# A change to a kernel

A Trainium2 kernel in raw Bass. Each change is traced through the code before it is run; then its result is given, and at the end why.

## The inputs

From the reference program:

~~~python
D_MODEL = 1024
BATCH = 1
SEQ = 512
DEPTH = 2
PLE_DIM = 256
HEAD_DIM = 64
SB_WIDTH = D_MODEL // 4
SB_HEADS = SB_WIDTH // HEAD_DIM
MLA_WIDTH = D_MODEL // 2
MLA_HEADS = MLA_WIDTH // HEAD_DIM
MLA_NOPE_DIM = 64
MLA_ROPE_DIM = 32
MLA_V_DIM = HEAD_DIM
MLA_Q_RANK = 384
MLA_KV_RANK = 256
CONV_WIDTH = D_MODEL // 4
CONV_K = 3
MIX_WIDTH = SB_WIDTH + MLA_WIDTH + CONV_WIDTH
IN_SIZES = (SB_WIDTH, SB_WIDTH, SB_WIDTH,
            MLA_Q_RANK, MLA_KV_RANK, MLA_ROPE_DIM,
            CONV_WIDTH, CONV_WIDTH, CONV_WIDTH)
IN_WIDTH = sum(IN_SIZES)
D_FF = 2816
Q_BLOCK = 128
ROPE_BASE = 10000.0
EPS = 1e-6
NEG_INF = -1e30
DEPTH_2 = 1
POOL_WINDOWS = (2, 4, 8, 16)
POOL_GROUPS = len(POOL_WINDOWS)
POOL_WIDTH = D_MODEL // 2
POOL_GROUP_DIM = POOL_WIDTH // POOL_GROUPS
RNN_WIDTH = D_MODEL
RNN_HEADS = 16
RNN_HEAD_DIM = RNN_WIDTH // RNN_HEADS
RNN_CONV = 4
LRU_C = 8.0
D_FF_2 = 3 * D_MODEL
FFN_CONV = 3
N_BRANCH = 2
RMS_EPS = 1e-6
IN_POOL = POOL_WIDTH
def setup_inputs(seed=0):
    out = dict(first_inputs(seed))
    for name, value in second_inputs(seed + 1).items():
        if name != "x":
            out[name + "_2"] = value
    return out
def setup_inputs(seed=0):
    import zlib
    import numpy as np
    out = dict(_drawn_inputs(seed))
    spreads = {}
    factors = {'g_mla_q': 7.43,
     'g_mla_kv': 4.621,
     'g_ffn2_post': 2.736,
     'g_ple_pre': 3.691,
     'g_mix_post_2': 2.882,
     'pool_scale_2': 3.359,
     'b_rg_gates_2': 50.554,
     'g_ffn_post_2': 3.14,
     'ffn_conv_b_2': 8.0,
     'g_ple_gate_2': 8.0,
     'g_ple_post_2': 6.029,
     'conv_b_2': 3.296}
    for name, (base, spread) in spreads.items():
        noise = np.random.default_rng([zlib.crc32(name.encode()), seed]).standard_normal(out[name].shape)
        drawn = base * np.exp(spread * noise) if base else spread * noise
        out[name] = __import__('jax').numpy.asarray(drawn.astype(out[name].dtype))
    for name, factor in factors.items():
        out[name] = (out[name] * factor).astype(out[name].dtype)
    return out
~~~

## The kernel

This version passes the check below. Parts that the changes do not touch are left out, as marked.

~~~python
from contextlib import ExitStack
import numpy as np
import concourse.bass as bass
from concourse import mybir
F32 = mybir.dt.float32
F32R = mybir.dt.float32r
BF16 = mybir.dt.bfloat16
I32 = mybir.dt.int32
ACT = mybir.ActivationFunctionType
ALU = mybir.AluOpType
AXX = mybir.AxisListType.X
P = 128
T = 512
# ... lines 14 to 16 left out
LAYERS = 2
FF = 2816
FF2 = 3072
# ... lines 20 to 23 left out
UNIT = 1024
# ... lines 25 to 27 left out
ROPE = 32
QK = HD + ROPE
# ... lines 30 to 32 left out
POOL_WINDOWS = (2, 4, 8, 16)
NEG_INF = -1e30
ROPE_BASE = 10000.0
# ... lines 36 to 43 stand in the diff
QUARTERS = {"b11": (0, 0), "sum": (0, 0), "b22": (1, 1), "b21": (1, 0), "third": (0, 1)}
ADDED = {"sum": (0, 1), "third": (1, 1)}
SPLIT_OF = ("b11", "sum", "sum", "b21", "third", "b22", "sum")
# ... lines 47 to 50 left out
    def done(self, *events):
        self.count += self.step
        for event in events:
            assert self.table.get(event, self.count) == self.count, event
            self.table[event] = self.count
        return self.handle, self.step
    def at(self, *event):
        return self.handle, self.table[event] if self.counted else 1
# ... lines 59 to 66 left out
def param_rows():
# ... lines 68 to 70 left out
    second = [[("g_mix_pre_2", 8), ("g_mix_post_2", 8), ("pool_scale_2", 4), ("conv_w_2", 32),
               ("conv_b_2", 8), ("b_rg_gates_2", 16), ("lru_lambda_2", 8), ("g_ffn_pre_2", 8)],
              [("g_ffn_post_2", 8), ("ffn_conv_w_2", 72), ("ffn_conv_b_2", 24), ("g_ple_gate_2", 8),
               ("g_ple_post_2", 8)]]
    return layer, second
# ... lines 76 to 82 stand in the diff
        for s, kind in enumerate(STAGES):
            if kind == "ffn":
# ... lines 85 to 94 left out
    def rows(self, name, layer, first, k, col, width):
        source = self.a[name][layer, first:first + k * P, col:col + width]
        return source.rearrange("(k p) n -> p k n", p=P), (k, width)
    def heads(self, name, layer, first, width, lo, hi):
# ... lines 99 to 110 stand in the diff
            for kp in range(4):
                self.add((s, "gu", g, kp), self.rows(gate, l, kp * 256, 2, g * 256, 256),
# ... lines 113 to 117 left out
        for no, (col, width) in enumerate(((512, 512), (1024, 512), (1440, 512), (1952, 256), (0, 512))):
# ... lines 119 to 149 left out
    def first(self, s):
# ... lines 151 to 158 left out
    def tiles(self):
        own = {u: NSPLIT + i for s in range(len(STAGES)) for i, u in enumerate(self.held(s))}
        own.update({u: 2 * NSPLIT + i for s in (4, 8) for i, u in enumerate(self.first(s)[:2])})
        tile, before, last, ring = [], [], {}, 0
        for u in range(len(self.units)):
            t = own.get(u, ring % NSPLIT)
            ring += u not in own
            tile.append(t)
            before.append(last.get(t))
# ... lines 168 to 174 stand in the diff
        def load(key, parts, slot, stage=None):
            order.append((key, parts, slot, held_by.get(slot), stage))
            slot_of[key], held_by[slot] = slot, key
        for u, parts in enumerate(self.units):
            name = names[u]
            s = name[0]
# ... lines 181 to 187 stand in the diff
                for q in QUARTERS:
# ... lines 189 to 202 left out
def build_program(nc, a, out):
    with ExitStack() as ctx:
# ... lines 205 to 212 left out
        def at(name, shape, dt, offset):
            return nc.alloc_sbuf_tensor_at(name, shape, dt, offset=int(offset))
        def sb(name, shape, dt=F32):
            size = 4
            for n in shape[1:]:
                size *= n
            return at(name, shape, dt, take(size))
# ... lines 220 to 227 left out
        R = sb("R", [P, T])
        RP = sb("RP", [P, T])
        g_at = cursor[0]
        G = [sb(f"G{i}", [P, T]) for i in range(2)]
        U = [sb(f"U{i}", [P, T]) for i in range(2)]
        posi = at("posi", [P, T], I32, g_at)
        ang, turns = U
        rope_at = take(4 * KB)
# ... lines 236 to 238 left out
        par = sb("par", [P, 2 * 75 + 92 + 120])
        first_gains = sb("first_gains", [P, DC])
        eps = sb("eps", [P, 1])
        tiny = sb("tiny", [P, 1])
# ... lines 243 to 253 stand in the diff
        ntri = consts[:, 3 * P:4 * P]
# ... lines 255 to 260 left out
        cosT = at("cosT", [P, T], F32, rope_at)
# ... lines 262 to 272 stand in the diff
        SL = hid_tile("SL", [P, 4, 4, HALF], 64, F32R)
# ... lines 274 to 299 left out
        PTOK = hid_tile("PTOK", [P, 2, T], 44)
# ... lines 301 to 328 left out
        PH = hid_tile("PH", [P, TC, T], 88, F32R)
# ... lines 330 to 336 stand in the diff
        high = sem("s_weights_high")
        low = sem("s_weights_low")
        pe = sem("s_tensor")
        act = sem("s_scalar")
        vec = sem("s_vector")
        pool = sem("s_gpsimd")
        added = {q: sem(f"s_weights_added_{q}", 16) for q in ADDED}
# ... lines 344 to 353 left out
        stored = sem("s_stored", 16)
# ... lines 355 to 361 stand in the diff
        first_row = 0
# ... lines 363 to 366 left out
        for part in second_rows:
# ... lines 368 to 385 left out
        def col2(name, n):
            return par[:, cs[name] + n:cs[name] + n + 1]
        def groups(s):
# ... lines 389 to 394 stand in the diff
            return tile[:].rearrange("p (c t) -> p c t", c=2)
# ... lines 396 to 406 left out
        def raw_of(u):
            if u in product_of:
                s, g, ph = product_of[u]
# ... lines 410 to 422 left out
        def third(bank):
            return ps[bank][:].rearrange("p (u c) -> p u c", u=2)
# ... lines 425 to 434 left out
        def split_high(e, u):
            n = W.size(u)
            if u not in product_of:
                e.wait_ge(*landed[raw_of(u)].at(u))
            else:
                s, g, ph = product_of[u]
                if ph in (1, 4):
                    e.wait_ge(*added[SPLIT_OF[ph]].at(s, g))
                elif ph in (2, 6):
                    e.wait_ge(*vec.at("weight_sum", s, g, ph))
                else:
                    e.wait_ge(*quarter_landed(s, g, SPLIT_OF[ph]))
            tiles_free(e, u)
            e.activation(WH[tile_of[u]][:, 0:n], raw[raw_of(u)][:, 0:n], ACT.Copy).then_inc(*high.done((u,)))
        def split_low(e, u):
            n = W.size(u)
            e.wait_ge(*high.at(u))
            e.tensor_tensor(WL[tile_of[u]][:, 0:n], raw[raw_of(u)][:, 0:n], WH[tile_of[u]][:, 0:n].bitcast(F32),
                            ALU.subtract).then_inc(*low.done((u,)))
# ... lines 454 to 458 left out
        MIX_AHEAD = {s: [W[s, "in", no, kp] for no in range(1, 5) for kp in range(4)] +
# ... lines 460 to 463 left out
        STEPS = MLA_HEADS // 2 * TC
# ... lines 465 to 476 left out
        def sync_program(e):
            for key, parts, slot, earlier, stage in loads:
# ... lines 479 to 484 left out
                for source, shape in parts:
# ... lines 486 to 488 left out
                    k, width = shape
# ... lines 490 to 606 left out
        def tensor_group(e, s, name, units, cols, banks, free, after={}, early=None):
# ... lines 608 to 681 left out
        def group_banks(g):
            return range(4) if g % 2 == 0 else range(4, DC)
# ... lines 684 to 691 left out
        def tensor_first_rows(e, units, operand, ready, free, banks=range(DC)):
# ... lines 693 to 721 left out
        def tensor_last_rows(e, s, units, operand, ready, free, banks=range(DC)):
# ... lines 723 to 725 left out
            for h in range(2):
                order = ([(k, b) for k in held for b in range(4)] + [(k, b) for b in range(4, DC) for k in held]
                         if h == 0 else [(k, b) for b in range(DC) for k in held])
                for k, b in order:
                    u = units[k]
                    if h == 0 and b == 0:
                        e.wait_ge(*low.at(u))
# ... lines 733 to 744 left out
                        tensor_first_squares(e, s)
# ... lines 746 to 752 stand in the diff
        def tensor_seven(e, s, g):
            x, y, z = group_banks(g)[:3]
            x_free, _, z_free, _ = group_free(s, g - 2)
# ... lines 756 to 766 left out
            for ph, (bank, opens, operand, waits) in enumerate(products):
                u = W[s, "seven", g, ph]
                e.wait_ge(*low.at(u))
# ... lines 770 to 776 left out
                last.then_inc(*pe.done(("seven", s, g, ph), ("unit", u)))
        def tensor_ffn(e, s):
            n_groups = groups(s)
            def cols(i, j):
                first = (i % 2) * 512 + j * 256 + (i // 2) * P
                return slice(first, first + P)
            tensor_first_group(e, s, "gate_up0", cols, rows_free(s - 1) if s else [[]] * 4)
            for g in range(1, n_groups):
                if g > 1:
# ... lines 786 to 801 stand in the diff
                             [*group_banks(n_groups), *group_banks(n_groups - 1)])
# ... lines 803 to 806 left out
        def tensor_embeddings(e, s, c, first_bank, free):
            u = W[s, "proj", c]
            e.wait_ge(*low.at(u))
            e.wait_ge(*vec.at("tokens_low", s))
            for i in range(4):
                b = first_bank + i
                for wait in free[i]:
# ... lines 814 to 828 left out
            tensor_group(e, s, "gate", [W[s, "gate", 0, kp] for kp in range(4)], wide, range(4),
                         [[act.at("embedding", s, b)] for b in range(4)], {(3, 1, 0): both_squares})
# ... lines 831 to 883 left out
        def tensor_mix(e, s):
# ... lines 885 to 888 left out
            def keys_rope():
                e.wait_ge(*vec.at("rope_weights", s, DC - 1))
                e.wait_ge(*act.at("x_scale", s))
                for kc in range(DC):
                    rows = slice(kc % 4 * ROPE, kc % 4 * ROPE + ROPE)
# ... lines 894 to 919 left out
            free = [[act.at("lat_exp", s, STEPS - 1, h)] for h in range(2)]
# ... lines 921 to 1178 left out
        def scalar_x_scale(e, s):
            e.wait_ge(*pe.at("x_squares", s))
            inverse_root(e, R[:], ps[7][:], D, "x_scale", s)
        def scalar_x_sum_high(e, s):
            e.wait_ge(*vec.at("x_sum", s))
            e.activation(two(XSH), TZ[:, :, part(0)], ACT.Copy).then_inc(*act.done(("x_sum_high", s)))
# ... lines 1185 to 1299 left out
        def scalar_first_high(e, u, c, *event):
            e.activation(WH[tile_of[u]][:, c], raw[raw_of(u)][:, c], ACT.Copy).then_inc(*high.done(event))
        def scalar_first_input(e, n, columns, *halves):
            e.activation(HH[:, n, columns], X[:, n, columns], ACT.Copy, scale=pre_gain(0, n)).then_inc(*act.done(
                *[("h_high", 0, h, n) for h in halves]))
        def scalar_masks(e):
            e.wait_ge(*consts_in.at("consts"))
            e.wait_ge(*pe.at("warm"))
            for i, c0 in enumerate((0, 5 * P, 6 * P)):
                e.activation(masks[:, i, :], consts[:, c0:c0 + P], ACT.Copy).then_inc(*act.done(("masks", i)))
            e.wait_ge(*act.at("masks", 2))
            e.activation(round_ones[:], ones, ACT.Copy).then_inc(*act.done(("round_ones",)))
        def scalar_tables(e):
            for name, table in (("sin", sinT), ("cos", cosT)):
# ... lines 1314 to 1320 stand in the diff
                e.activation(HF[:, (n + 4) % DC, :], X[:, n, :], ACT.Copy, scale=pre_gain(s, n)).then_inc(*act.done(
# ... lines 1322 to 1327 left out
        def scalar_sum_high(e, s, i):
            e.wait_ge(*vec.at("input_sum", s, i))
            if s == 0 and i == 0:
                e.wait_ge(*low.at(FIRST - 1))
            e.activation(SH[:, i, :, :], SF[:, i, :, :], ACT.Copy).then_inc(*act.done(("input_high", s, i)))
        def scalar_copy(e, s, g, name, ph, bank, target, *waits):
            e.wait_ge(*pe.at("seven", s, g, ph))
            for wait in waits:
                e.wait_ge(*wait)
            e.activation(target, third(bank), ACT.Copy).then_inc(*act.done((name, s, g)))
        def scalar_silu(e, s, g, j):
            e.wait_ge(*vec.at("evacuated", s, g, 2 * j))
# ... lines 1340 to 1358 stand in the diff
                scalar_full(e, s, *range(5))
            scalar_full(e, s, 5)
            split_high(e, ahead[1])
# ... lines 1362 to 1402 stand in the diff
                    scalar_hidden_high(e, s, 1)
# ... lines 1404 to 1453 stand in the diff
            e.wait_ge(*tokens_in.at("tokens", s))
            if s == LAST:
                e.wait_ge(*pe.at("unit", W[s - 1, "down", 15]))
            e.activation(token_high(s)[:], tokens[:], ACT.Copy).then_inc(*act.done(("tokens_high", s)))
        def scalar_sigmoid(e, s, n, columns, event):
            e.wait_ge(*vec.at("gated", *event[1:]))
            e.activation(Y[:, n, columns], Y[:, n, columns], ACT.Sigmoid).then_inc(*act.done(event))
        def scalar_ple(e, s):
# ... lines 1462 to 1467 left out
            def wide_square(n):
# ... lines 1469 to 1471 left out
                e.activation(SQ_WIDE[1 - n % 2][:] if n else U[0][:], Y[:, n, :], ACT.Square).then_inc(*act.done(
# ... lines 1473 to 1525 left out
        def scalar_mix(e, s):
            ahead = list(MIX_AHEAD[s])
# ... lines 1528 to 1556 left out
        def scalar_attention(e, s):
# ... lines 1558 to 1565 left out
            def q_nope(b):
                e.wait_ge(*pe.at("q_nope", s, b))
                for q in range(2):
                    e.activation(QM[0:HD, 2 * b + q, :], ps[b][q * HD:(q + 1) * HD, :], ACT.Copy,
                                 scale=QK ** -0.5).then_inc(*act.done(("q_nope", s, b) if q else ("q_nope", s, b, 0)))
# ... lines 1571 to 1774 left out
        def stt(e, o, in0, scalar, in1, op0, op1):
            return e.scalar_tensor_tensor(out=o, in0=in0, scalar=scalar, in1=in1, op0=op0, op1=op1)
# ... lines 1777 to 1815 left out
        def vector_tables(e):
            e.wait_ge(*pos_in.at("positions"))
            e.tensor_copy(ang[:], posi[:]).then_inc(*vec.done(("angle", 0)))
            e.wait_ge(*consts_in.at("consts"))
            e.wait_ge(*vec.at("angle", 0))
            e.tensor_scalar(ang[:], ang[:], inv, None, ALU.mult).then_inc(*vec.done(("angle",)))
            for name, t, quarter in (("sin", sinT, 0.0), ("cos", cosT, 0.25)):
                e.wait_ge(*(vec.at("angle") if name == "sin" else vec.at("sin")))
                e.tensor_scalar(turns[:], ang[:], 1.0 / TWO_PI, quarter, ALU.mult, ALU.add).then_inc(*vec.done((name, 0)))
                e.wait_ge(*vec.at(name, 0))
                e.tensor_scalar(turns[:], turns[:], MAGIC, MAGIC, ALU.add, ALU.subtract).then_inc(*vec.done((name, 1)))
                e.wait_ge(*vec.at(name, 1))
                stt(e, t[:], turns[:], -C1, ang[:], ALU.mult, ALU.add).then_inc(*vec.done((name, 2)))
                for i, c in enumerate((-C2, -C3)):
                    e.wait_ge(*vec.at(name, 2 + i))
                    stt(e, t[:], turns[:], c, t[:], ALU.mult, ALU.add).then_inc(*vec.done((name, 3 + i)))
                e.wait_ge(*vec.at(name, 4))
                e.tensor_scalar(t[:], t[:], quarter * TWO_PI, 3.1415925, ALU.add, ALU.min).then_inc(*vec.done((name, 5)))
                e.wait_ge(*vec.at(name, 5))
                e.tensor_scalar(t[:], t[:], -3.1415925, None, ALU.max).then_inc(*vec.done((name,)))
# ... lines 1836 to 1854 left out
        def vector_x_sum_low(e, s):
            e.wait_ge(*act.at("x_sum_high", s))
            e.tensor_tensor(two(XSL), TZ[:, :, part(0)], two(XSH).bitcast(F32), ALU.subtract).then_inc(*vec.done(
                ("x_sum_low", s)))
# ... lines 1859 to 1896 left out
        def vector_end(e, s):
# ... lines 1898 to 1940 left out
        def vector_tokens(e, s, tokens):
            e.wait_ge(*act.at("tokens_high", s))
            e.tensor_tensor(token_low(s)[:], tokens[:], token_high(s)[:].bitcast(F32), ALU.subtract).then_inc(*vec.done(
                ("tokens_low", s)))
        def scaled(e, o, bank, s, *event):
            return e.tensor_tensor(o, ps[bank][:], R[:], ALU.mult).then_inc(*vec.done(event))
# ... lines 1947 to 1966 left out
        def vector_sum_low(e, s, i):
            e.wait_ge(*act.at("input_high", s, i))
# ... lines 1969 to 1975 stand in the diff
            target = raw_quarter(s, g, "sum")
            e.tensor_tensor(target[:], target[:], raw_quarter(s, g, other)[:], ALU.add).then_inc(*vec.done(
                ("weight_sum", s, g, ph)))
        def vector_gate_scale(e, s, g, j):
            e.wait_ge(*pe.at(f"gate_up{g}", s, 2 * j))
            scaled(e, G[j][:], group_banks(g)[2 * j], s, "evacuated", s, g, 2 * j)
# ... lines 1982 to 1996 stand in the diff
                e.wait_ge(*act.at("c21", s, g))
                e.wait_ge(*vec.at("c22", s, g))
# ... lines 1999 to 2017 stand in the diff
            vector_sums(e, s, True)
            vector_variance(e, s)
            e.wait_ge(*act.at("x_scale", s))
# ... lines 2021 to 2026 stand in the diff
                vector_tokens(e, s + 1, PTOK)
# ... lines 2028 to 2031 left out
            for i in range(3):
                split_low(e, after_seven(s, 1, i))
                if i < 2:
# ... lines 2035 to 2052 stand in the diff
                split_low(e, after_seven(s, g, 0))
                if g == last:
# ... lines 2055 to 2058 left out
                    vector_hidden_low(e, s, 1)
                vector_weight_sum(e, s, g + 1, 2)
# ... lines 2061 to 2139 stand in the diff
                ("gated", *event)))
        def vector_gated(e, s, n, columns, gate, *events):
            e.wait_ge(*act.at("gate", *gate))
            e.tensor_tensor(Y[:, n, columns], Y[:, n, columns], E[:, n, columns], ALU.mult).then_inc(*vec.done(*events))
        def vector_ple(e, s):
# ... lines 2145 to 2155 left out
            e.wait_ge(*act.at("x_scale", s))
# ... lines 2157 to 2267 left out
        def vector_mix(e, s):
            ahead = list(MIX_AHEAD[s])
# ... lines 2270 to 2361 left out
            e.tensor_tensor(CV[:, 4 + j, :], CV[:, 4 + j, :], CV[:, j, :], ALU.mult).then_inc(*vec.done(("conv", s, j)))
# ... lines 2363 to 2512 left out
        def vector_mix2(e, s):
# ... lines 2514 to 2670 left out
            fetch(4)
# ... lines 2672 to 2684 stand in the diff
            for s, kind in enumerate(STAGES):
                if s in SEVEN:
# ... lines 2687 to 2707 left out
        def gpsimd_mix2(e, s):
            for g in range(4):
                width = POOL_WINDOWS[g]
# ... lines 2711 to 2734 left out
        def _(e):
            sync_program(e)
        @block.scalar
        def _(e):
            scalar_program(e)
        @block.vector
        def _(e):
            vector_program(e)
        @block.gpsimd
        def _(e):
            gpsimd_program(e)
        @block.tensor
        def _(e):
# ... lines 2748 to 2755 left out
def constant_table():
# ... lines 2757 to 2775 left out
    c[:, 8 * P + 17 + ROPE:] = c[:, 7 * P:8 * P].reshape(P, 4, ROPE).sum(1)
    return c
# ... lines 2778 to 2785 stand in the diff
    v["x"] = np.ascontiguousarray(x.reshape(P, DC, T).transpose(1, 0, 2))
    for name in ("p", "p_2"):
# ... lines 2788 to 2793 stand in the diff
    for name in [name for name, _ in layer] + [name for part in second for name, _ in part]:
# ... lines 2795 to 2810 left out
~~~

## The check

Each version is built for the chip and then run in the instruction-level simulator with its race detector on. The run must end, and the outputs must be finite and agree with the reference within bounds. A version can fail by a data race, a semaphore race, a deadlock, NaN or inf, wrong values, a read of memory that it has not written, or a refusal by the build. The simulator fills memory that was never written with NaN and refuses most reads of bytes that still belong to an earlier tile.

## Change 1, to the kernel above

~~~diff
--- before.py
+++ after.py
@@ -36,8 +36,7 @@
 CONSTS = 8 * P + 1 + 16 + 64
 KB = 1024
 HALF = T // 2
-SEVEN = (0, 2, 4, 6)
-SEVEN_GROUPS = range(2, 11)
+SEVEN = (0, 2, 4, 6, 9)
 PHASES = 7
 SUM_PRODUCTS = (1, 2, 4, 5)
 EXTRA = 4
@@ -76,7 +75,9 @@
 STAGES = ("ffn", "mix", "ffn", "ple") * LAYERS + ("mix2", "ffn", "ple")
 LAST = len(STAGES) - 1
 def layer_of(s):
-    return s // 4
+    return s // 4 if s < 8 else 0
+def seven_groups(s):
+    return range(2, (FF2 if s > 8 else FF) // 256)
 class Weights:
     def __init__(self, a):
         self.a, self.units, self.place = a, [], {}
@@ -99,12 +100,12 @@
         source = self.a[name][layer, first:first + P, :].rearrange("p (h c) -> p h c", c=width)
         return source[:, :, lo:hi], (MLA_HEADS, hi - lo)
     def ffn(self, s):
-        l = layer_of(s) if s < 8 else 0
+        l = layer_of(s)
         gate, up, down, width, shift = (
             ("w_up_2", "w_up_2", "w_down_2", FF2, FF2) if s > 8 else
             ("w1_gate", "w1_up", "w1_down", FF, 0) if s % 4 == 0 else ("w2_gate", "w2_up", "w2_down", FF, 0))
         for g in range(width // 256):
-            if s in SEVEN and g in SEVEN_GROUPS:
+            if g in seven_groups(s):
                 for ph in range(PHASES):
                     self.add((s, "seven", g, ph))
                 continue
@@ -168,7 +169,8 @@
             last[t] = u
         return tile, before
     def quarter(self, s, g, q):
-        return self.a["w1_quarters" if s % 4 == 0 else "w2_quarters"][layer_of(s), g, q[0], q[1]]
+        name = "up_quarters" if s > 8 else "w1_quarters" if s % 4 == 0 else "w2_quarters"
+        return self.a[name][layer_of(s), g, q[0], q[1]]
     def loads(self):
         names = {u: key for key, u in self.place.items()}
         order, slot_of, held_by, turn, queue = [], {}, {}, 0, []
@@ -181,7 +183,7 @@
             if name[1] == "seven":
                 if name[3]:
                     continue
-                first = name[2] == SEVEN_GROUPS[0]
+                first = name[2] == seven_groups(s)[0]
                 if first:
                     queue = [NRAW + FIRST + EXTRA - 1, turn, 1 - turn, *range(NRAW + FIRST, NRAW + FIRST + EXTRA - 1)]
                     untouched = set(queue[3:])
@@ -243,11 +245,10 @@
         first_means = sb("first_means", [P, 16])
         stats = sb("stats", [P, 12])
         masks = sb("masks", [P, 3, P], BF16)
-        fw_cols = sb("fw_cols", [P, 4, 2])
         spare_raw = sb("spare_raw", [P, UNIT])
         Q5C = sb("Q5C", [P, 2, HALF])
         VE = sb("VE", [P, T])
-        C = at("C", [P, 2, 2, 2, HALF], F32, g_at)
+        C = at("C", [P, 2, 2, T], F32, g_at)
         ident = consts[:, 0:P]
         ones = consts[:, P:2 * P]
         nones = consts[:, 2 * P:3 * P]
@@ -262,11 +263,9 @@
         sinT = at("sinT", [P, T], F32, rope_at + 2 * KB)
         def hid_tile(name, shape, kb, dt=F32):
             return at(name, shape, dt, hid_at + kb * KB)
-        HIDH = hid_tile("HIDH", [P, 24, T], 0, F32R)
-        HIDL = hid_tile("HIDL", [P, 24, T], 48, F32R)
-        HIDF = hid_tile("HIDF", [P, 22, T], 0)
-        HIDL_LOW = hid_tile("HIDL_LOW", [P, 22, T], 0, F32R)
-        HIDH_HIGH = hid_tile("HIDH_HIGH", [P, 22, T], 48, F32R)
+        HIDF = hid_tile("HIDF", [P, 24, T], 0)
+        HIDL_LOW = hid_tile("HIDL_LOW", [P, 24, T], 0, F32R)
+        HIDH_HIGH = hid_tile("HIDH_HIGH", [P, 24, T], 48, F32R)
         HF = hid_tile("HF", [P, DC, T], 8)
         SH = hid_tile("SH", [P, 4, 4, HALF], 48, F32R)
         SF = hid_tile("SF", [P, 4, 4, HALF], 64)
@@ -330,7 +329,7 @@
         gate_blocks = hid_tile("gate_blocks", [P, DC, P], 88)
         pw = at("pw", [P, TC, P], F32, rope_at)
         lam = at("lam", [P, 3, 8], F32, rope_at + 2 * KB)
-        CG = [at(f"CG{j}", [P, T], F32, rope_at + 2 * KB * j) for j in range(2)]
+        CG = at("CG", [P, 2, T], F32, rope_at)
         banks = ctx.enter_context(nc.psum_tensor("banks", [P, DC, T], F32))
         ps = [banks[:, i, :] for i in range(DC)]
         landed = [sem(f"s_weights_landed{i}", 16) for i in range(NRAW + FIRST + EXTRA)]
@@ -355,7 +354,7 @@
         W = Weights(a)
         tile_of, before_in_tile = W.tiles()
         loads, slot_of = W.loads()
-        product_of = {W[s, "seven", g, ph]: (s, g, ph) for s in SEVEN for g in SEVEN_GROUPS for ph in range(PHASES)}
+        product_of = {W[s, "seven", g, ph]: (s, g, ph) for s in SEVEN for g in seven_groups(s) for ph in range(PHASES)}
         first_units = [W.first(s) for s in range(len(STAGES))]
         layer_rows, second_rows = param_rows()
         cp, cs, widths = {}, {}, []
@@ -389,6 +388,8 @@
             return (FF2 if s > 8 else FF) // 256
         def part(h):
             return slice(h * HALF, (h + 1) * HALF)
+        def quadrant(t, j):
+            return C[:, :, j, part(t)]
         def pair(tile, m, h):
             return tile[:, 2 * m:2 * m + 2, part(h)]
         def two(tile):
@@ -746,7 +747,7 @@
         def wide(i, j):
             return slice(j * 512 + i * P, j * 512 + i * P + P)
         def group_free(s, g):
-            if s in SEVEN and g in SEVEN_GROUPS:
+            if g in seven_groups(s):
                 return [[act.at("c21", s, g)], [act.at("c11", s, g)], [vec.at("c12", s, g)],
                         [vec.at("evacuated", s, g % 2, 3)]]
             return [[vec.at("evacuated", s, g, i)] for i in range(4)]
@@ -786,16 +787,14 @@
                     free = group_free(s, g - 2)
                 else:
                     free = (second_free(s - 1) if s else [[], [], []]) + [[act.at("x_scale", s)]]
-                    if s in SEVEN:
-                        free[3].append(vec.at("variance", s))
-                if s in SEVEN and g in SEVEN_GROUPS:
+                    free[3].append(vec.at("variance", s))
+                if g in seven_groups(s):
                     tensor_seven(e, s, g)
                     continue
                 tensor_group(e, s, f"gate_up{g}", [W[s, "gu", g, kp] for kp in range(4)], cols, group_banks(g), free,
                              early=(lambda: tensor_x_squares(e, s)) if g == 1 else None)
             tensor_last_rows(e, s, [W[s, "down", k] for k in range(2 * n_groups)],
-                             lambda k: ((HIDH_HIGH if s in SEVEN else HIDH)[:, k, :],
-                                        (HIDL_LOW if s in SEVEN else HIDL)[:, k, :]),
+                             lambda k: (HIDH_HIGH[:, k, :], HIDL_LOW[:, k, :]),
                              lambda k: [vec.at("hidden_low", s, k)],
                              [group_free(s, n_groups - (1 if b in group_banks(n_groups - 1) else 2))[b % 4]
                               for b in range(DC)],
@@ -1314,7 +1313,7 @@
                 e.wait_ge(*vec.at(name))
                 e.activation(table[:], table[:], ACT.Sin).then_inc(*act.done((name,)))
         def after_seven(s, g, i):
-            return W[s, "seven", g + 1, i] if g < SEVEN_GROUPS[-1] else W[s, "down", i]
+            return W[s, "seven", g + 1, i] if g < seven_groups(s)[-1] else W[s, "down", i]
         def scalar_full(e, s, *chunks):
             for n in chunks:
                 e.wait_ge(*vec.at("x", s, 1, n // 2) if s else vec.at("h_low", 0, 1, n))
@@ -1340,19 +1339,43 @@
             e.activation(G[j][:], G[j][:], ACT.Silu).then_inc(*act.done(("gate", s, g, j)))
         def scalar_silu_half(e, s, g, t):
             e.wait_ge(*vec.at("gate_scaled", s, g, t))
-            e.activation(C[:, 0, t, :, :], C[:, 0, t, :, :], ACT.Silu).then_inc(*act.done(("gate_half", s, g, t)))
+            e.activation(C[:, 0, :, part(t)], C[:, 0, :, part(t)], ACT.Silu).then_inc(*act.done(("gate_half", s, g, t)))
+        def scalar_tap(e, s, g, j, columns, *event):
+            e.activation(CG[:, j, columns], G[j][:, columns], ACT.Identity, bias=col2("ffn_conv_b_2", 2 * g + j),
+                         scale=col2("ffn_conv_w_2", 48 + 2 * g + j)).then_inc(*act.done(event))
+        def scalar_taps(e, s, g):
+            for j in range(2):
+                e.wait_ge(*vec.at("evacuated", s, g, 2 * j))
+                if g:
+                    e.wait_ge(*vec.at("hidden", s, 2 * g - 2 + j))
+                scalar_tap(e, s, g, j, slice(0, T), "tap", s, g, j)
+        def scalar_taps_half(e, s, g, t):
+            e.wait_ge(*vec.at("gate_scaled", s, g, t))
+            e.wait_ge(*(vec.at("hidden", s, 3) if g == seven_groups(s)[0] else vec.at("hidden_half", s, g - 1, t)))
+            for j in range(2):
+                scalar_tap(e, s, g, j, part(t), "tap_half", s, g, t, j)
+        def scalar_gelu(e, s, g, j):
+            e.wait_ge(*vec.at("gate_conv", s, g, j))
+            e.activation(CG[:, j, :], CG[:, j, :], ACT.Gelu_apprx_tanh).then_inc(*act.done(("gate", s, g, j)))
+        def scalar_gelu_half(e, s, g, t):
+            e.wait_ge(*vec.at("gate_conv_half", s, g, t))
+            e.activation(CG[:, :, part(t)], CG[:, :, part(t)], ACT.Gelu_apprx_tanh).then_inc(*act.done(
+                ("gate_half", s, g, t)))
+        def first_half_read(s, g):
+            return vec.at("gate_conv_half", s, g, 1) if s > 8 else vec.at("hidden_half", s, g, 0)
         def scalar_hidden_high(e, s, k):
             e.wait_ge(*vec.at("hidden", s, k))
             if k < 16:
-                e.wait_ge(*pe.at("seven", s, SEVEN_GROUPS[-1], SUM_PRODUCTS[k % 8 // 2]))
+                e.wait_ge(*pe.at("seven", s, seven_groups(s)[-1], SUM_PRODUCTS[k % 8 // 2]))
             else:
-                e.wait_ge(*low.at(W[s, "seven", SEVEN_GROUPS[-1], 6]))
+                e.wait_ge(*low.at(W[s, "seven", seven_groups(s)[-1], 6]))
             e.activation(HIDH_HIGH[:, k, :], HIDF[:, k, :], ACT.Copy).then_inc(*act.done(("hidden_high", s, k)))
         def scalar_c21(e, s, g):
-            scalar_copy(e, s, g, "c21", 6, group_banks(g)[0], C[:, :, 1, 0, :])
-        def scalar_seven(e, s):
+            scalar_copy(e, s, g, "c21", 6, group_banks(g)[0], quadrant(1, 0))
+        def scalar_ffn(e, s):
+            conv = s > 8
             ahead = [W[s, "gu", 1, kp] for kp in range(4)]
-            last = SEVEN_GROUPS[-1]
+            last = seven_groups(s)[-1]
             split_high(e, ahead[0])
             scalar_x_sum_high(e, s)
             if s == 0:
@@ -1362,41 +1385,57 @@
             scalar_full(e, s, 6, 7)
             scalar_x_scale(e, s)
             split_high(e, ahead[2])
+            if conv:
+                scalar_taps(e, s, 0)
             split_high(e, ahead[3])
             if s in (2, 6):
                 scalar_tokens(e, s + 1, PTOK)
-            scalar_silu(e, s, 0, 0)
-            scalar_silu(e, s, 0, 1)
+            for j in range(2):
+                if conv:
+                    scalar_gelu(e, s, 0, j)
+                else:
+                    scalar_silu(e, s, 0, j)
             scalar_sum_high(e, s, 0)
             scalar_sum_high(e, s, 1)
             for i in range(3):
                 split_high(e, after_seven(s, 1, i))
                 if i < 2:
                     scalar_sum_high(e, s, 2 + i)
-            for g in SEVEN_GROUPS:
+            for g in seven_groups(s):
                 x, y, z = group_banks(g)[:3]
-                first = g == SEVEN_GROUPS[0]
+                first = g == seven_groups(s)[0]
                 if not first:
                     scalar_c21(e, s, g - 1)
+                    if conv:
+                        scalar_gelu_half(e, s, g - 1, 0)
                 split_high(e, W[s, "seven", g, 3])
-                if first:
+                if conv and first:
+                    scalar_taps(e, s, 1)
+                elif conv:
+                    scalar_taps_half(e, s, g - 1, 1)
+                elif first:
                     scalar_silu(e, s, 1, 0)
                     scalar_silu(e, s, 1, 1)
                 else:
                     scalar_silu_half(e, s, g - 1, 1)
                 scalar_copy(e, s, g, "p1", 0, x, third(y), group_free(s, g - 2)[1][0])
                 split_high(e, W[s, "seven", g, 4])
+                if conv and first:
+                    scalar_gelu(e, s, 1, 0)
+                    scalar_gelu(e, s, 1, 1)
+                elif conv:
+                    scalar_gelu_half(e, s, g - 1, 1)
                 scalar_copy(e, s, g, "q5", 1, z, Q5C[:], *([] if first else [vec.at("c22", s, g - 1)]))
                 split_high(e, W[s, "seven", g, 5])
-                scalar_copy(e, s, g, "u2", 2, x, C[:, :, 0, 1, :],
-                            vec.at("hidden", s, 3) if first else vec.at("hidden_half", s, g - 1, 0))
+                scalar_copy(e, s, g, "u2", 2, x, quadrant(0, 1), *((vec.at("hidden", s, 3),) if first else (
+                    vec.at("hidden_half", s, g - 1, 0), first_half_read(s, g - 1))))
                 split_high(e, W[s, "seven", g, 6])
-                scalar_copy(e, s, g, "c11", 3, y, C[:, :, 0, 0, :],
-                            vec.at("hidden", s, 3) if first else vec.at("hidden_half", s, g - 1, 0))
+                scalar_copy(e, s, g, "c11", 3, y, quadrant(0, 0), *((vec.at("hidden", s, 3),) if first else (
+                    vec.at("hidden_half", s, g - 1, 0), first_half_read(s, g - 1))))
                 split_high(e, after_seven(s, g, 0))
                 if g == last:
                     scalar_hidden_high(e, s, 0)
-                scalar_copy(e, s, g, "u3", 4, x, C[:, :, 1, 1, :],
+                scalar_copy(e, s, g, "u3", 4, x, quadrant(1, 1),
                             vec.at("hidden", s, 3) if first else vec.at("hidden_half", s, g - 1, 1))
                 split_high(e, after_seven(s, g, 1))
                 if g == last:
@@ -1404,50 +1443,25 @@
                 split_high(e, after_seven(s, g, 2))
                 if g == last:
                     scalar_hidden_high(e, s, 2)
-                scalar_silu_half(e, s, g, 0)
+                if conv:
+                    scalar_taps_half(e, s, g, 0)
+                else:
+                    scalar_silu_half(e, s, g, 0)
             scalar_c21(e, s, last)
-            scalar_silu_half(e, s, last, 1)
-            for k in range(3, FF // P):
+            if conv:
+                scalar_gelu_half(e, s, last, 0)
+                scalar_taps_half(e, s, last, 1)
+                scalar_gelu_half(e, s, last, 1)
+            else:
+                scalar_silu_half(e, s, last, 1)
+            rows = 2 * groups(s)
+            for k in range(3, rows):
                 split_high(e, W[s, "down", k])
-                for n in range(2 * k - 3, min(2 * k - 1, FF // P)):
+                for n in range(2 * k - 3, min(2 * k - 1, rows)):
                     scalar_hidden_high(e, s, n)
                 if s == 0 and k == 10:
                     scalar_tables(e)
-            scalar_end(e, s)
-        def scalar_ffn(e, s):
-            if s in SEVEN:
-                scalar_seven(e, s)
-                return
-            n_groups = groups(s)
-            second = s > 8
-            for g in range(n_groups):
-                ahead = ([W[s, "gu", g + 1, kp] for kp in range(4)] if g < n_groups - 1 else
-                         [W[s, "down", k] for k in range(4)])
-                if g == 1 and s in (2, 6):
-                    scalar_tokens(e, s + 1, PTOK)
-                for kp in range(3):
-                    if g == 0 and kp == 1:
-                        scalar_x_sum_high(e, s)
-                    if g == 0 and kp == 2:
-                        scalar_x_scale(e, s)
-                    split_high(e, ahead[kp])
-                for j in range(2):
-                    if second:
-                        e.wait_ge(*vec.at("gate_conv", s, g, j, 0))
-                        e.activation(CG[j][:], CG[j][:], ACT.Gelu_apprx_tanh).then_inc(*act.done(("gate", s, g, j)))
-                    else:
-                        e.wait_ge(*vec.at("evacuated", s, g, 2 * j))
-                        e.activation(G[j][:], G[j][:], ACT.Silu).then_inc(*act.done(("gate", s, g, j)))
-                split_high(e, ahead[3])
-                for j in range(2):
-                    e.wait_ge(*vec.at("hidden", s, 2 * g + j))
-                    e.activation(HIDH[:, 2 * g + j, :], U[j][:], ACT.Copy).then_inc(*act.done(
-                        ("hidden_high", s, 2 * g + j)))
-            for k in range(4, 2 * n_groups):
-                split_high(e, W[s, "down", k])
-                if s == 0 and k == 10:
-                    scalar_tables(e)
-                if s == LAST - 1 and k == 20:
+                if conv and k == 20:
                     scalar_tokens(e, LAST, PTOK2)
             scalar_end(e, s)
         def scalar_tokens(e, s, tokens):
@@ -1969,7 +1983,7 @@
             e.tensor_tensor(SL[:, i, :, :], SF[:, i, :, :], SH[:, i, :, :].bitcast(F32), ALU.subtract).then_inc(
                 *vec.done(("input_low", s, i)))
         def vector_weight_sum(e, s, g, ph):
-            if g > SEVEN_GROUPS[-1]:
+            if g not in seven_groups(s):
                 return
             other = {2: "b22", 6: "b21"}[ph]
             e.wait_ge(*quarter_landed(s, g, other))
@@ -1982,15 +1996,15 @@
         def vector_hidden(e, s, g, j):
             e.wait_ge(*act.at("gate", s, g, j))
             e.wait_ge(*pe.at(f"gate_up{g}", s, 2 * j + 1))
-            e.tensor_tensor(HIDF[:, 2 * g + j, :], G[j][:], ps[group_banks(g)[2 * j + 1]][:], ALU.mult).then_inc(
+            e.tensor_tensor(HIDF[:, 2 * g + j, :], CG[:, j, :] if s > 8 else G[j][:], ps[group_banks(g)[2 * j + 1]][:], ALU.mult).then_inc(
                 *vec.done(("evacuated", s, g, 2 * j + 1), ("hidden", s, 2 * g + j)))
         def vector_c22(e, s, g):
             e.wait_ge(*act.at("u3", s, g))
-            e.tensor_tensor(C[:, :, 1, 1, :], Q5C[:], C[:, :, 1, 1, :], ALU.subtract).then_inc(*vec.done(("c22", s, g)))
+            e.tensor_tensor(quadrant(1, 1), Q5C[:], quadrant(1, 1), ALU.subtract).then_inc(*vec.done(("c22", s, g)))
         def vector_c12(e, s, g):
             e.wait_ge(*act.at("u2", s, g))
             e.wait_ge(*pe.at("seven", s, g, 5))
-            e.tensor_tensor(C[:, :, 0, 1, :], third(group_banks(g)[2]), C[:, :, 0, 1, :], ALU.subtract).then_inc(
+            e.tensor_tensor(quadrant(0, 1), third(group_banks(g)[2]), quadrant(0, 1), ALU.subtract).then_inc(
                 *vec.done(("c12", s, g)))
         def vector_half_scale(e, s, g, t):
             if t:
@@ -1999,19 +2013,43 @@
             else:
                 e.wait_ge(*act.at("c11", s, g))
                 e.wait_ge(*vec.at("c12", s, g))
-            e.tensor_tensor(C[:, 0, t, :, :], C[:, 0, t, :, :], R[:, part(t)].unsqueeze(1).to_broadcast([P, 2, HALF]),
-                            ALU.mult).then_inc(*vec.done(("gate_scaled", s, g, t)))
+            gates = C[:, 0, :, part(t)]
+            e.tensor_tensor(gates, gates, R[:, part(t)].unsqueeze(1).to_broadcast([P, 2, HALF]), ALU.mult).then_inc(
+                *vec.done(("gate_scaled", s, g, t)))
         def vector_half_hidden(e, s, g, t):
             e.wait_ge(*act.at("gate_half", s, g, t))
-            e.tensor_tensor(HIDF[:, 2 * g:2 * g + 2, part(t)], C[:, 0, t, :, :], C[:, 1, t, :, :], ALU.mult).then_inc(
+            gates = (CG if s > 8 else C[:, 0])[:, :, part(t)]
+            e.tensor_tensor(HIDF[:, 2 * g:2 * g + 2, part(t)], gates, C[:, 1, :, part(t)], ALU.mult).then_inc(
                 *vec.done(("hidden_half", s, g, t), *([("hidden", s, 2 * g), ("hidden", s, 2 * g + 1)] if t else [])))
         def vector_hidden_low(e, s, k):
             e.wait_ge(*act.at("hidden_high", s, k))
             e.tensor_tensor(HIDL_LOW[:, k, :], HIDF[:, k, :], HIDH_HIGH[:, k, :].bitcast(F32), ALU.subtract).then_inc(
                 *vec.done(("hidden_low", s, k)))
-        def vector_seven(e, s):
+        def vector_conv(e, s, g):
+            for j in range(2):
+                e.wait_ge(*act.at("tap", s, g, j))
+                for k, sh in ((1, 1), (0, 2)):
+                    if k == 0:
+                        e.wait_ge(*vec.at("gate_tap", s, g, j))
+                    stt(e, CG[:, j, sh:T], G[j][:, 0:T - sh], col2("ffn_conv_w_2", 24 * k + 2 * g + j), CG[:, j, sh:T],
+                        ALU.mult, ALU.add).then_inc(*vec.done(("gate_tap" if k else "gate_conv", s, g, j)))
+        def vector_conv_half(e, s, g, t):
+            for k, sh in ((1, 1), (0, 2)):
+                for j in range(2):
+                    if k:
+                        e.wait_ge(*act.at("tap_half", s, g, t, j))
+                    else:
+                        e.wait_ge(*vec.at("gate_tap_half", s, g, t, j))
+                    columns = slice(HALF if t else sh, T if t else HALF)
+                    before = slice(columns.start - sh, columns.stop - sh)
+                    stt(e, CG[:, j, columns], G[j][:, before], col2("ffn_conv_w_2", 24 * k + 2 * g + j),
+                        CG[:, j, columns], ALU.mult, ALU.add).then_inc(*vec.done(
+                            ("gate_tap_half", s, g, t, j) if k else ("gate_conv_half", s, g, t) if j else
+                            ("gate_conv_first", s, g, t)))
+        def vector_ffn(e, s):
+            conv = s > 8
             ahead = [W[s, "gu", 1, kp] for kp in range(4)]
-            last = SEVEN_GROUPS[-1]
+            last = seven_groups(s)[-1]
             split_low(e, ahead[0])
             vector_x_sum_low(e, s)
             split_low(e, ahead[1])
@@ -2021,6 +2059,8 @@
             vector_gate_scale(e, s, 0, 0)
             vector_gate_scale(e, s, 0, 1)
             split_low(e, ahead[2])
+            if conv:
+                vector_conv(e, s, 0)
             vector_sums(e, s, False)
             split_low(e, ahead[3])
             if s in (2, 6):
@@ -2035,18 +2075,30 @@
                     if i:
                         vector_weight_sum(e, s, 2, 2)
                     vector_sum_low(e, s, 2 + i)
-            for g in SEVEN_GROUPS:
-                if g == SEVEN_GROUPS[0]:
+            for g in seven_groups(s):
+                first = g == seven_groups(s)[0]
+                if first:
                     vector_gate_scale(e, s, 1, 0)
                     vector_gate_scale(e, s, 1, 1)
                     split_low(e, W[s, "seven", g, 3])
+                    if conv:
+                        vector_conv(e, s, 1)
+                        split_low(e, W[s, "seven", g, 4])
                     vector_hidden(e, s, 1, 0)
                     vector_hidden(e, s, 1, 1)
+                elif conv:
+                    vector_half_scale(e, s, g - 1, 1)
+                    vector_half_hidden(e, s, g - 1, 0)
+                    split_low(e, W[s, "seven", g, 3])
+                    vector_conv_half(e, s, g - 1, 1)
+                    split_low(e, W[s, "seven", g, 4])
+                    vector_half_hidden(e, s, g - 1, 1)
                 else:
                     vector_half_scale(e, s, g - 1, 1)
                     split_low(e, W[s, "seven", g, 3])
                     vector_half_hidden(e, s, g - 1, 1)
-                split_low(e, W[s, "seven", g, 4])
+                if not conv:
+                    split_low(e, W[s, "seven", g, 4])
                 split_low(e, W[s, "seven", g, 5])
                 vector_weight_sum(e, s, g, 6)
                 split_low(e, W[s, "seven", g, 6])
@@ -2061,79 +2113,26 @@
                 vector_c12(e, s, g)
                 vector_half_scale(e, s, g, 0)
                 split_low(e, after_seven(s, g, 2))
-                vector_half_hidden(e, s, g, 0)
+                if conv:
+                    vector_conv_half(e, s, g, 0)
+                else:
+                    vector_half_hidden(e, s, g, 0)
             vector_hidden_low(e, s, 2)
             vector_half_scale(e, s, last, 1)
+            if conv:
+                vector_half_hidden(e, s, last, 0)
+                vector_conv_half(e, s, last, 1)
             vector_half_hidden(e, s, last, 1)
-            for k in range(3, FF // P):
+            rows = 2 * groups(s)
+            for k in range(3, rows):
                 split_low(e, W[s, "down", k])
-                for n in range(2 * k - 3, min(2 * k - 1, FF // P)):
+                for n in range(2 * k - 3, min(2 * k - 1, rows)):
                     vector_hidden_low(e, s, n)
                 if s == 0 and k == 10:
                     vector_tables(e)
-            vector_end(e, s)
-        def vector_ffn(e, s):
-            if s in SEVEN:
-                vector_seven(e, s)
-                return
-            n_groups = groups(s)
-            second = s > 8
-            for g in range(n_groups):
-                ahead = ([W[s, "gu", g + 1, kp] for kp in range(4)] if g < n_groups - 1 else
-                         [W[s, "down", k] for k in range(4)])
-                if g == 1 and s in (2, 6):
-                    vector_tokens(e, s + 1, PTOK)
-                for kp in range(3):
-                    if g == 0 and kp == 1:
-                        vector_x_sum_low(e, s)
-                    split_low(e, ahead[kp])
-                if g == 0:
-                    e.wait_ge(*act.at("x_scale", s))
-                if second:
-                    vector_conv_columns(e, s, g)
-                for j in range(2):
-                    if g and second:
-                        e.wait_ge(*vec.at("gate_conv", s, g - 1, j, 2))
-                    e.wait_ge(*pe.at(f"gate_up{g}", s, 2 * j))
-                    scaled(e, G[j][:], group_banks(g)[2 * j], s, "evacuated", s, g, 2 * j)
-                    if g:
-                        e.wait_ge(*act.at("hidden_high", s, 2 * g - 2 + j))
-                    e.wait_ge(*pe.at(f"gate_up{g}", s, 2 * j + 1))
-                    scaled(e, U[j][:], group_banks(g)[2 * j + 1], s, "evacuated", s, g, 2 * j + 1)
-                    if second:
-                        vector_conv(e, s, g, j)
-                split_low(e, ahead[3])
-                for j in range(2):
-                    e.wait_ge(*act.at("gate", s, g, j))
-                    e.wait_ge(*vec.at("evacuated", s, g, 2 * j + 1))
-                    e.tensor_tensor(U[j][:], U[j][:], (CG if second else G)[j][:], ALU.mult).then_inc(*vec.done(
-                        ("hidden", s, 2 * g + j)))
-                for j in range(2):
-                    k = 2 * g + j
-                    e.wait_ge(*act.at("hidden_high", s, k))
-                    e.tensor_tensor(HIDL[:, k, :], U[j][:], HIDH[:, k, :].bitcast(F32), ALU.subtract
-                                    ).then_inc(*vec.done(("hidden_low", s, k)))
-            for k in range(4, 2 * n_groups):
-                split_low(e, W[s, "down", k])
-                if s == 0 and k == 10:
-                    vector_tables(e)
-                if s == LAST - 1 and k == 20:
+                if conv and k == 20:
                     vector_tokens(e, LAST, PTOK2)
             vector_end(e, s)
-        def vector_conv_columns(e, s, g):
-            taps = par[:, cs["ffn_conv_w_2"]:cs["ffn_conv_w_2"] + 72].rearrange("p (k c) -> p k c", k=3)
-            bias = cs["ffn_conv_b_2"] + 2 * g
-            e.tensor_copy(fw_cols[:, 0:3, :], taps[:, :, 2 * g:2 * g + 2]).then_inc(*vec.done(("conv_taps", g)))
-            e.tensor_copy(fw_cols[:, 3, :], par[:, bias:bias + 2]).then_inc(*vec.done(("conv_bias", g)))
-        def vector_conv(e, s, g, j):
-            e.wait_ge(*vec.at("evacuated", s, g, 2 * j))
-            e.wait_ge(*vec.at("conv_bias", g))
-            e.tensor_scalar(CG[j][:], G[j][:], fw_cols[:, 2, j:j + 1], fw_cols[:, 3, j:j + 1], ALU.mult, ALU.add
-                            ).then_inc(*vec.done(("gate_conv", s, g, j, 2)))
-            for k, sh in ((1, 1), (0, 2)):
-                e.wait_ge(*vec.at("gate_conv", s, g, j, k + 1))
-                stt(e, CG[j][:, sh:T], G[j][:, 0:T - sh], fw_cols[:, k, j:j + 1], CG[j][:, sh:T], ALU.mult, ALU.add
-                    ).then_inc(*vec.done(("gate_conv", s, g, j, k)))
         def vector_gate(e, s, n, columns, *event, bank=None):
             e.wait_ge(*pe.at("gate", *event))
             e.tensor_tensor(Y[:, n, columns], ps[n if bank is None else bank][:, columns], R[:, columns], ALU.mult).then_inc(*vec.done(
@@ -2672,13 +2671,14 @@
             assert not ahead
             vector_end(e, s)
         def gpsimd_weight_sums(e, s):
-            for g in SEVEN_GROUPS:
+            for g in seven_groups(s):
                 for q, other in ADDED.items():
                     e.wait_ge(*quarter_landed(s, g, q))
-                    if g > SEVEN_GROUPS[0]:
+                    if g > seven_groups(s)[0]:
                         e.wait_ge(*added[q].at(s, g - 1))
                     elif s:
-                        e.wait_ge(*added[q].at(s - 2, SEVEN_GROUPS[-1]))
+                        before = SEVEN[SEVEN.index(s) - 1]
+                        e.wait_ge(*added[q].at(before, seven_groups(before)[-1]))
                     e.dma_start(raw_quarter(s, g, q)[:], W.quarter(s, g, other), accum_op=ALU.add).then_inc(
                         *added[q].done((s, g)))
         def gpsimd_program(e):
@@ -2778,8 +2778,9 @@
 def by_columns(v):
     return v.T.reshape(-1, P, v.shape[0]).transpose(1, 0, 2)
 def quarters(gate, up):
-    both = np.stack([gate, up], 1).reshape(LAYERS, 2, 4, 2, P, FF // 256, 2, P)
-    return np.ascontiguousarray(both.transpose(0, 5, 3, 6, 4, 1, 2, 7)).reshape(LAYERS, FF // 256, 2, 2, P, UNIT)
+    layers, _, width = gate.shape
+    both = np.stack([gate, up], 1).reshape(layers, 2, 4, 2, P, width // 256, 2, P)
+    return np.ascontiguousarray(both.transpose(0, 5, 3, 6, 4, 1, 2, 7)).reshape(layers, width // 256, 2, 2, P, UNIT)
 def layout(inputs):
     v = {name: np.ascontiguousarray(inputs[name]) for name in INPUTS}
     x = by_columns(v["x"][0])
@@ -2788,6 +2789,7 @@
         v[name] = np.ascontiguousarray(np.stack([by_columns(one[0]) for one in v[name]]))
     for name in ("w1", "w2"):
         v[name + "_quarters"] = quarters(v[name + "_gate"], v[name + "_up"])
+    v["up_quarters"] = quarters(v["w_up_2"][:, :, :FF2], v["w_up_2"][:, :, FF2:])
     layer, second = param_rows()
     rows = [v[name][l].reshape(k, P) for l in range(LAYERS) for name, k in layer]
     rows += [v[name][0].reshape(k, P) for part in second for name, k in part]
~~~

### Trace

**Step 1, the hunks in order.**
- `SEVEN` gains stage 9; `SEVEN_GROUPS` becomes `seven_groups(s)`.
- `layer_of` returns 0 from stage 8 on.
- `ffn` and `loads` use the new range; in `quarter`, stage 9 reads `up_quarters`.
- `fw_cols` goes; `C` becomes `[P, 2, 2, T]` at `g_at`.
- `HIDH`/`HIDL` go; `HIDF`, `HIDL_LOW` and `HIDH_HIGH` get 24 rows.
- `CG` becomes one tile at `rope_at`; `quadrant` is added.
- `group_free` and `tensor_ffn` lose their `s in SEVEN` tests.
- Scalar: `scalar_tap*` and `scalar_gelu*`, merged `scalar_ffn`.
- Vector: `vector_conv`, `vector_conv_half`, merged `vector_ffn`.
- GpSimd: previous stage looked up through `SEVEN`.
- Host: `quarters` takes any width; `up_quarters` is made.

**Step 2, ranges.** The ffn stages are 0, 2, 4, 6 and 9, exactly `SEVEN`. Groups are 2..10 for FF = 2816 and 2..11 for FF2 = 3072. The `group_free` test has no stage test, but its printed callers are ffn stages. `after_seven(9, 11, i)` gives `down` i. The down rows use groups 11 and 10 for banks 4-7 and 0-3, both in the range.

**Step 3, host layout.** Each half of `w_up_2` is (1, 1024, 3072). The stack is (1, 2, 1024, 3072), reshaped to (1, 2, 4, 2, 128, 12, 2, 128), with 4·2·128 = 1024 and 12·2·128 = 3072. The result is (1, 12, 2, 2, 128, 1024), indexed `[layer_of(9) = 0, g, q0, q1]`. The gate is the first half, matching the old shift FF2. The declaration of DRAM inputs is left out.

**Step 4, the new `C`.** The old order was (gate/up, half, chunk, column). The new one is (gate/up, chunk, T), 8 KiB over G0, G1, U0 and U1. So `C[:, 0, j, :]` is `G[j]`, and `quadrant(t, j)` is [P, 2, 256], the shape of `third(bank)`. c11, u2, c21 and u3 land at (t, j) = (0,0), (0,1), (1,0) and (1,1), as before. Half scale takes `C[:, 0, :, part(t)]`, both chunks of one half, with R over the same columns.

**Step 5, convolution indices.** For t = 0, k = 1, columns are 1..255 and sources 0..254; k = 0 gives 2..255 from 0..253. For t = 1 the columns are 256..511, with sources 255..510 and 254..509. These reach into the first half of the scaled gate. The parameter column `24 * k + 2 * g + j` peaks at 48 + 22 + 1 = 71, inside 72. The Identity ACTIVATE gives tap 2 times gate plus bias; per-partition scale and bias are allowed operands, as the Trainium skill's ScalarE page states.

**Step 6, may columns 254 and 255 be overwritten before the second-half convolution reads them?** Their next writers are u2 and c11 of the next group. Both wait on `first_half_read`, which for stage 9 is `gate_conv_half(g-1, 1)`. That event sits on the last stt of `vector_conv_half(g-1, 1)`. The second-half writer u3 waits `hidden_half(g-1, 1)`, later still. `scalar_c21(g)` writes columns 256.. of chunk 0, while `vector_conv_half(g, 0)` reads at most column 254. No overlap remains.

**Step 7, `CG` reuse.** For g = 0 the tap waits for `evacuated`, hence for gate_up0, as the old vector writer did. For g = 1 it waits `hidden` 0 and 1. For g = 2 each half waits `hidden(s, 3)`; for g = 5 it waits `hidden_half(4, t)`. These are the readers of the bytes replaced. Each k = 1 stt waits for its tap, each k = 0 stt for its k = 1 stt, gelu for the last stt, and hidden for gelu. The same-engine chain is semaphored, which the VectorE page requires.

**Step 8, do scalar and vector block each other?** First trip, g = 2. Scalar: high 3, taps(1), p1, high 4, gelu(1), q5, high 5, u2. Vector: gate scales, low 3, conv(1), low 4, hidden(1), low 5. Taps need only the scales and the earlier hidden rows. Low 4 needs high 4, issued before gelu; gelu needs conv(1), before low 4. u2 needs `hidden` 3, which needs gelu(1). No cycle.

Middle trip, g = 6. Scalar: c21(5), gelu_half(5,0), high 3, taps_half(5,1), p1, high 4, gelu_half(5,1). Vector: scale(5,1), hidden(5,0), low 3, conv(5,1), low 4, hidden(5,1). gelu_half(5,0) needs conv(5,0), the vector's last work of trip 5, and that needs taps_half(5,0), issued after high of `after_seven` 2. u2 then waits on events already reachable.

Last trip, g = 11. After the loop scalar does c21, gelu 0, taps 1, gelu 1; vector does scale 1, hidden 0, conv 1, hidden 1. It aligns.

**Step 9, hidden rows.** `HIDF` fills 0..48 KiB and `HIDH_HIGH` 48..96 KiB, the extents of the old `HIDH` and `HIDL`. `HF` holds 8..24 KiB, rows 4..11, written from group 2 on. Rows 22 and 23 newly cover 44..48 KiB, where `PTOK` lies; stage 9 uses `PTOK2`, and stages 2 and 6 stop at row 21. SH (48..64) is rows 0..7 and SL (64..80) rows 8..15, guarded by `SUM_PRODUCTS[k % 8 // 2]`. High rows from 16 start at 80 KiB and wait for the last split of product 6. At trip k the high rows 2k-3 and 2k-2 are made: k = 3 gives 3 and 4, k = 12 gives 21 and 22, k = 13 gives 23. All are ready before their down products.

**Step 10, tokens.** `scalar_tokens(LAST, PTOK2)` and `vector_tokens(LAST, PTOK2)` stay at k = 20, and the scalar one waits for the PE on down 15. Rows below 16 occupy the same offsets in both halves of the arena as before. The address of `PTOK2` is left out; an overlap with `spare_raw`, `Q5C` or `VE`, which stage 9 now uses, cannot be excluded.

**Step 11, first stage-9 use of the sum buffers and extra raw slots.** `scalar_full` waits on `vec.at("x", s, 1, ...)`, the previous stage's final residual. The wait that lets the sync queue fill slots inside the arena after mix2, whose `PH` lies at 88..96 KiB, is in left-out lines. The GpSimd predecessor for stage 9 is 6, group 10, an event that exists; stages 2, 4 and 6 get s - 2 as before.

**Step 12, is the missing factor R on up handled?** The old branch scaled U by R; the new one does not. R is per token, so it commutes with the down product, and the post norm can absorb it if eps is corrected. `vector_variance` runs and PE waits for it on bank 7. The ending code is left out, but stages 0, 2, 4 and 6 use the same scheme.

**Step 13, weighing.** The printed lines show no fault. The riskiest new access is the second-half convolution reading columns 254 and 255 of the first half; `first_half_read` closes it. What remains is unseen placement (`PTOK2`, slot release after mix2) and the unseen ending code. The forecast is a pass.

Verdict before the run: it passes the check (chance of passing: 77 in 100).

### Result

The version read memory that it had not written, or went out of bounds.

~~~text
RuntimeError: Attempt to read data for sbuf tensor G0_64 (id: 21) accessed memory that's potentially conflicting with
  - C_81 (line 216, 
~~~

## Trying a fix

The message, cut after `C_81 (line 216, `, reports a read through G0 of bytes that conflict with `C`. `C` starts at `g_at`, so `C[:, 0, j, :]` and `G[j]` share bytes under two tile names. In groups 0 and 1 `vector_gate_scale` writes `G[j]`, and `scalar_taps` and `vector_conv` may read it there. From group 2 of stage 9 c11, u2, c21, u3 and `vector_half_scale` write through `C`, but `scalar_tap` reads `G[j][:, columns]` and `vector_conv_half` reads `G[j][:, before]`. Step 4 took equal addresses for enough. The first such read is likely the j = 0 tap of group 2; the change's new G reads set it off. A repair must read each gate through its writer's tile: both half readers need it, and the full ones must keep `G`.

~~~diff
--- before.py
+++ after.py
@@ -1342,5 +1342,6 @@
             e.activation(C[:, 0, :, part(t)], C[:, 0, :, part(t)], ACT.Silu).then_inc(*act.done(("gate_half", s, g, t)))
         def scalar_tap(e, s, g, j, columns, *event):
-            e.activation(CG[:, j, columns], G[j][:, columns], ACT.Identity, bias=col2("ffn_conv_b_2", 2 * g + j),
+            gate = C[:, 0, j, columns] if g in seven_groups(s) else G[j][:, columns]
+            e.activation(CG[:, j, columns], gate, ACT.Identity, bias=col2("ffn_conv_b_2", 2 * g + j),
                          scale=col2("ffn_conv_w_2", 48 + 2 * g + j)).then_inc(*act.done(event))
         def scalar_taps(e, s, g):
@@ -2043,5 +2044,5 @@
                     columns = slice(HALF if t else sh, T if t else HALF)
                     before = slice(columns.start - sh, columns.stop - sh)
-                    stt(e, CG[:, j, columns], G[j][:, before], col2("ffn_conv_w_2", 24 * k + 2 * g + j),
+                    stt(e, CG[:, j, columns], C[:, 0, j, before], col2("ffn_conv_w_2", 24 * k + 2 * g + j),
                         CG[:, j, columns], ALU.mult, ALU.add).then_inc(*vec.done(
                             ("gate_tap_half", s, g, t, j) if k else ("gate_conv_half", s, g, t) if j else
~~~

Groups 2 to 11 now read the scaled gate through `C`, the tile that wrote it, and groups 0 and 1 still read `G`. Addresses, shapes, semaphore counts and space stay as they were, so the patch itself adds little risk. The stopped run had not shown the rest of stage 9: the placement of `PTOK2`, the slots filled after mix2 and the ending code are left out and could hide a second fault. A pass is likely. Chance of passing: 85 in 100.

The patched version passed the check.

The run confirms that the two half readers were what stopped the check; it does not show which read came first, nor test either hunk alone, and the patched version was not run on a chip. The patch only quiets the check: addresses, values and waits are unchanged, so the program does the same as before. It gives up nothing. "the full ones must keep `G`" holds only while `vector_gate_scale` writes `G[j][:]`. Moving that write and all its readers, `scalar_silu` and `vector_hidden` included, to `C` should also serve, but that was not run.

## Why change 1 failed

The rule is the check's own: it refuses most "reads of bytes that still belong to an earlier tile", and ownership goes with the tile that wrote, not with the address. Before the change, groups under seven products wrote and read their gates through `C`, and stage 9 wrote and read them through `G`. On a chip (not run) only addresses count, and the wait on `gate_scaled` orders the tap after the writes: only the checker objects.

The trace in hindsight. Step 4 computed that "`C[:, 0, j, :]` is `G[j]`" and treated equal bytes as equal tiles. Steps 5 and 6 then followed columns 254 and 255 and their overwriting, but never asked under which name each column had last been written. That question had to be put at every `G[j]` read.

The printed code answers it: `scalar_taps` and `vector_conv` come after a write through `G[j][:]` and are sound, while both new half functions read `G[j]` after writes through `C`. `scalar_silu_half` and `vector_half_hidden` show the safe pattern, with the gate read through `C`.

Step 13 ranked the access of `vector_conv_half` as riskiest and closed it by `first_half_read`. That wait does order the bytes, but it says nothing about their owner. Its sentence "The printed lines show no fault" is false: the writes through `C` and the reads through `G[j]` are both printed. The patched version needed no change to the column numbers of step 5 or the waits of steps 6 and 7.

To carry over. When a change adds or moves reads or writes of a buffer that has two overlapping allocations, list for each read the handle of the last write to those bytes. Equal addresses and correct semaphores do not satisfy a checker that tracks ownership by tile.
